# A change to a kernel

A Trainium2 kernel in raw Bass. Each change is traced through the code before it is run; then its result is given, and at the end why.

## The inputs

From the reference program:

~~~python
D_MODEL = 2048
BATCH = 1
SEQ = 256
DEPTH = 1
N_BRANCH = 4
MIX_W = D_MODEL // 4
POOL_GROUPS = 4
POOL_WINDOWS = (2, 4, 8, 16)
POOL_GC = MIX_W // POOL_GROUPS
POOL_OUT = D_MODEL // POOL_GROUPS
CONF_W = MIX_W
CONF_KERNEL = 31
SC_W = MIX_W
SC_KERNEL = 3
FN_GROUPS = 4
FN_GC = MIX_W // FN_GROUPS
OFF_A = 0
OFF_B = OFF_A + MIX_W
OFF_C = OFF_B + 2 * CONF_W
OFF_D = OFF_C + 3 * SC_W
OFF_G = OFF_D + MIX_W
N_IN = OFF_G + N_BRANCH * D_MODEL
N_GROUPS = 4
EXPERTS_PER_GROUP = 8
N_EXPERTS = N_GROUPS * EXPERTS_PER_GROUP
TOP_K = 2
D_EXPERT = D_MODEL // 4
EXPERT_BLOCK = 128
EPS = 1e-6
kernel_name = "hybrid_pool_conformer_shortconv_fnet_hmoe_adaln"
_drawn_inputs = setup_inputs
def setup_inputs(seed: int = 0) -> dict:
    key = jax.random.key(seed)
    ks = iter(jax.random.split(key, 32))
    L, D = DEPTH, D_MODEL
    def nrm(shape, scale):
        return jax.random.normal(next(ks), shape, jnp.float32) * scale
    return {
        "x": nrm((BATCH, SEQ, D), 1.0),
        "c": nrm((BATCH, D), 1.0),
        "ada_w": nrm((L, D, 6 * D), 0.5 * D ** -0.5),
        "ada_b": nrm((L, 6 * D), 0.01),
        "norm1_g": 1.0 + nrm((L, D), 0.02),
        "w_in": nrm((L, D, N_IN), D ** -0.5),
        "pool_w": nrm((L, POOL_GROUPS, POOL_GC, POOL_OUT), POOL_GC ** -0.5),
        "pool_scale": 1.0 + nrm((L, D), 0.02),
        "conf_dw_w": nrm((L, CONF_KERNEL, CONF_W), CONF_KERNEL ** -0.5),
        "conf_dw_b": nrm((L, CONF_W), 0.01),
        "conf_ln_g": 1.0 + nrm((L, CONF_W), 0.02),
        "conf_ln_b": nrm((L, CONF_W), 0.01),
        "conf_w_out": nrm((L, CONF_W, D), CONF_W ** -0.5),
        "sc_conv_w": nrm((L, SC_KERNEL, SC_W), SC_KERNEL ** -0.5),
        "sc_w_out": nrm((L, SC_W, D), SC_W ** -0.5),
        "fnet_w_out": nrm((L, MIX_W, D), MIX_W ** -0.5),
        "w_o": nrm((L, D, D), D ** -0.5),
        "norm2_g": 1.0 + nrm((L, D), 0.02),
        "rg_w": nrm((L, D, N_GROUPS), D ** -0.5),
        "rg_b": nrm((L, N_GROUPS), 0.01),
        "re_w": nrm((L, D, N_EXPERTS), D ** -0.5),
        "re_b": nrm((L, N_EXPERTS), 0.01),
        "exp_w1": nrm((L, N_EXPERTS, D, D_EXPERT), D ** -0.5),
        "exp_w3": nrm((L, N_EXPERTS, D, D_EXPERT), D ** -0.5),
        "exp_w2": nrm((L, N_EXPERTS, D_EXPERT, D), D_EXPERT ** -0.5),
        "final_g": 1.0 + nrm((D,), 0.02),
    }
def setup_inputs(seed=0):
    import zlib
    import numpy as np
    out = dict(_drawn_inputs(seed))
    spreads = {}
    factors = {'pool_scale': 16.62,
     'conf_dw_b': 8.0,
     'conf_ln_g': 21.099,
     'conf_ln_b': 34.809,
     'rg_b': 22.033,
     're_b': 30.777,
     'final_g': 7.459,
     'norm2_g': 4.314}
    for name, (base, spread) in spreads.items():
        noise = np.random.default_rng([zlib.crc32(name.encode()), seed]).standard_normal(out[name].shape)
        drawn = base * np.exp(spread * noise) if base else spread * noise
        out[name] = __import__('jax').numpy.asarray(drawn.astype(out[name].dtype))
    for name, factor in factors.items():
        out[name] = (out[name] * factor).astype(out[name].dtype)
    return out
~~~

## The kernel

This version passes the check below. Parts that the changes do not touch are left out, as marked.

~~~python
from contextlib import ExitStack
import concourse.bass as bass
from concourse import mybir
F32 = mybir.dt.float32
F32R = mybir.dt.float32r
BF16 = mybir.dt.bfloat16
I32 = mybir.dt.int32
ALU = mybir.AluOpType
ACT = mybir.ActivationFunctionType
AX_X = mybir.AxisListType.X
P = 128
D = 2048
S = 256
KT = D // P
TT = S // P
MIX = D // 4
MT = MIX // P
N_BRANCH = 4
GROUPS, PER_GROUP = 4, 8
NE = GROUPS * PER_GROUP
F = D // 4
FT = F // P
CONF_K, SC_K = 31, 3
EPS = 1e-6
POOL_WINDOWS = (2, 4, 8, 16)
OFF_A, OFF_B, OFF_C, OFF_D, OFF_G = 0, MIX, 3 * MIX, 6 * MIX, 7 * MIX
SLOT = 4096
N_SLOT = 7
W_SLOTS = 4
BW = 4
ADA = 5
H_HI = 6
AHEAD = 3
GATE_PIECES = KT // 2
ADA_FIRST = 4
HEAD = 3
PART = MIX
NWIN = 64
MAXWIN = S // NWIN
HALF = KT // 2
CHUNKS = 8
PAIRS = S * 2
PADDED = PAIRS + NWIN
MAXPASS = NE + (PAIRS - 1) // (NWIN + 1)
NPT = MAXPASS + 1
C_N1, C_ADA, C_N2 = 0, 16, 112
C_PS, C_DWB, C_LNG, C_LNB, C_SCW = 128, 144, 148, 152, 156
C_DW = 168
C_C = C_DW + CONF_K * MT
N_COL = C_C + KT
SH1, SC1, GT1, SH2, SC2, GT2 = range(6)
K_ID, K_ONE, K_TRI, K_IO8 = 0, 128, 256, 384
K_II, K_IDX, K_PASS = 400, 464, 465
N_KEEP = K_PASS + MAXPASS
N_MIXC = 1024 * 3 + 256
def build(nc, x, ada_w, w_in, pool_w, pool_scale, branch_w, w_o, rg_w, re_w, exp_w1, exp_w3, exp_w2, final_g,
          columns, router_b, keep_consts, mix_consts, iota_const, out):
    with ExitStack() as ctx:
        def sb(name, shape, dt=F32):
            return ctx.enter_context(nc.sbuf_tensor(name, shape, dt))
        def sem(name):
            return ctx.enter_context(nc.semaphore(name))
        base = (nc.sbuf_base + 31) // 32 * 32
        ring = sb("ring", [P, N_SLOT, SLOT])
        r_h = sb("r_h", [P, KT * S])
        r_b = sb("r_b", [P, KT * S])
        r_m = sb("r_m", [P, 4096 + 2048 + 2176 + 2048])
        r_c = sb("r_c", [P, N_MIXC])
        keep = sb("keep", [P, N_KEEP])
        col = sb("col", [P, N_COL])
        mod = sb("mod", [P, 6, KT])
# ... lines 72 to 75 left out
        def slot(s):
            return ring[:, s, :]
        hT = r_h[:, :].rearrange("p (c t) -> p c t", c=KT)
        x1 = r_h[:, :].rearrange("p (t d) -> p t d", t=TT)
# ... lines 80 to 91 left out
        diag = r_m[:, 8320:8320 + 2048].rearrange("p (c k) -> p c k", c=KT)
        acc = r_m[:, 8320:8320 + 2048]
        iota = r_m[:, 8320:8320 + 512]
        YS = r_m[:, 0:KT * PADDED].rearrange("p (c j) -> p c j", c=KT)
        e0 = KT * PADDED
        rw = r_m[:, e0:e0 + KT * 36].rearrange("p (c n) -> p c n", c=KT)
        silu_sb = r_m[:, e0 + 576:e0 + 832]
        logitT = r_m[0:36, e0 + 576:e0 + 832]
# ... lines 100 to 102 left out
        def at(name, shape, dt, offset):
            return nc.alloc_sbuf_tensor_at(name, shape, dt, offset=base + offset)
        def chunk(i):
            if i < 10:
                return ring[:, i // 2, (i % 2) * 2048:(i % 2 + 1) * 2048]
            return r_b[:, (i - 10) * 2048:(i - 9) * 2048]
# ... lines 109 to 117 left out
        y_sb = ring[:, 5, 1024:2048].rearrange("p (b n) -> p b n", b=2)
        xparts = at("xparts", [P, 3, TT, D], BF16, 90112)
        sel = r_c[:, 0:576].bitcast(BF16).rearrange("p (t j) -> p t j", t=TT)
        sel_e = r_c[:, 576:640].bitcast(BF16).rearrange("p (t n) -> p t n", t=TT)
        wT = r_c[:, 640:1664].rearrange("p (i t) -> p i t", i=4)
        hid = r_c[:, 1664:1920].rearrange("p (f n) -> p f n", f=FT)
        xs = r_c[:, 2176:2688].rearrange("p (c n) -> p c n", c=HALF)
        h_sb = r_m[:, e0:e0 + 512]
        selw = r_b[:, 1024:3072]
        fgrow = r_b[:, 2048:4096]
        squares = r_b[:, 0:2048]
        ident, ones, tri = keep[:, 0:128], keep[:, 128:256], keep[:, 256:384]
        io8 = keep[:, 384:400].rearrange("p (t e) -> p t e", t=TT)
        def head_w(i):
            return ring[:, i // 2, (i % 2) * 2048:(i % 2 + 1) * 2048].rearrange("p (k n) -> p k n", k=4)
# ... lines 133 to 142 left out
        ct = sb("ct", [32, 2, P])
        st = sb("st", [P, 3, NE])
        etab = sb("etab", [1, NPT], I32)
        otab = sb("otab", [1, NPT + 1], I32)
        ntab = sb("ntab", [1, 1], I32)
        ec = sb("ec", [32, 16])
        eh = sb("eh", [32, 3, MAXPASS])
        ps = ctx.enter_context(nc.psum_tensor("ps", [P, 8, 512], F32))
        def tiles(b, n=2):
            return ps[:, b:b + n, :].rearrange("p b (h t) -> p (b h) t", t=S)
# ... lines 153 to 208 left out
        logit_done = sem("logit_done")
# ... lines 210 to 214 left out
        start_done = sem("start_done")
        table_ready = sem("table_ready")
        selw_ready = sem("selw_ready")
        selw_t = sem("selw_t")
        wT_ready = sem("wT_ready")
        w13_in = [sem(f"w13_in{i}") for i in range(CHUNKS)]
        w2_in = [sem(f"w2_in{i}") for i in range(FT)]
        w13_used = sem("w13_used")
        w2_used = sem("w2_used")
# ... lines 224 to 228 left out
        turned = sem("turned")
        silu_done = sem("silu_done")
        hid_ready = sem("hid_ready")
        ye_copied = sem("ye_copied")
        ye_turned = sem("ye_turned")
        ye_saved = sem("ye_saved")
        parts_sub = sem("parts_sub")
        parts_act = sem("parts_act")
        col_done = sem("col_done")
        pass_hot = sem("pass_hot")
        pass_done = sem("pass_done")
        yT_done = sem("yT_done")
        yT_savedA = sem("yT_savedA")
        yT_savedV = sem("yT_savedV")
        comb_done = sem("comb_done")
        x2_ready = sem("x2_ready")
        sq_done = sem("sq_done")
        fin_ready = sem("fin_ready")
        fg_in = sem("fg_in")
# ... lines 248 to 260 left out
        UNIT_COLS = [OFF_B + MIX, OFF_B, OFF_C + MIX, OFF_C + 2 * MIX, OFF_C, OFF_D, OFF_A]
        N_UNIT = len(UNIT_COLS)
        Q_UNIT = 3
# ... lines 264 to 267 left out
        UNITS = N_UNIT + 16
        def u_bank(n):
            return 4 * (n % 2)
# ... lines 271 to 276 left out
        def _(sp):
# ... lines 278 to 384 left out
            def load_w2(e, f):
                sp.dma_start(chunk(CHUNKS + f),
                             e2_v[bass.ds(e, 1), :, f, :].rearrange("e p n -> (e p) n")
                             ).then_inc(w2_in[f], 16)
# ... lines 389 to 396 left out
                load_w2(0, q)
            sp.wait_ge(table_ready, 1)
            n_pass = sp.value_load(ntab[0:1, 0:1], min_val=NE, max_val=MAXPASS)
            sp.wait_ge(selw_t, 1)
            for q in range(2, 4):
                load_w2(0, q)
            with sp.Fori(1, MAXPASS) as p:
# ... lines 404 to 415 left out
            for f in range(FT):
                sp.wait_ge(w2_used, 4 * n_pass + f + 1)
                load_w2(last_e, f)
            sp.wait_ge(w2_used, 4 * n_pass + 8)
            sp.dma_start(fgrow, final_g.rearrange("(o d) -> o d", o=1).broadcast_to([P, D])).then_inc(fg_in, 16)
            for t in range(TT):
                sp.wait_ge(fin_ready, t + 1)
                sp.dma_start(out_v[:, t, :], slot(2)[:, t * D:(t + 1) * D]).then_inc(out_done, 16)
            sp.wait_ge(out_done, 32)
        @block.gpsimd
        def _(pool):
            pool.dma_start(r_c[:, :], mix_consts).then_inc(mixc_in, 16)
            pool.wait_ge(parts_act, 1)
            pool.wait_ge(h2_t, 8)
            nc.gpsimd.tensor_tensor(xn2, xn2, xparts[:, 0, :, :], ALU.subtract).then_inc(parts_sub, 1)
            pool.wait_ge(parts_act, 2)
            nc.gpsimd.tensor_tensor(xparts[:, 2, :, :], xn2, xparts[:, 1, :, :], ALU.subtract).then_inc(parts_sub, 1)
        @block.tensor
        def _(pe):
# ... lines 435 to 676 left out
                last = nc.tensor.transpose(ps[:, 1, t * 36:(t + 1) * 36], logitT[:, t * P:(t + 1) * P],
                                           ident[0:36, 0:36])
            last.then_inc(logit_t, 1)
            pe.wait_ge(mask_ready, 1)
            mall = ra[:, :, :, :].rearrange("p t g e -> p t (g e)")
            mm(ps[:, 1, 0:32], tri, mall[:, 0, :], start=True, stop=True)
            mm(ps[:, 1, 32:64], ones, mall[:, 0, :], start=True, stop=False)
# ... lines 684 to 690 left out
            pe.wait_ge(pass_hot, 1)
            mm(ps[0:1, 2, 0:MAXPASS], keep[0:32, K_IDX:K_IDX + 1], eh[:, 0, :], start=True, stop=True)
            mm(ps[0:1, 2, 64:64 + MAXPASS], ones[0:32, 0:1], eh[:, 1, :], start=True, stop=True)
            mm(ps[0:1, 2, 128:129], ones[0:32, 0:1], ct[:, 1, 0:1], start=True, stop=True).then_inc(pass_done, 1)
            gat = ps[:, 0, :].rearrange("p (c n) -> p c n", n=NWIN)
            def gather(half):
                for kk in range(HALF):
                    k = half * HALF + kk
                    for t in range(TT):
                        for i in range(3):
                            last = mm(gat[:, kk, :], xparts[:, i, t, k * P:(k + 1) * P], sel_e[:, t, :],
                                      start=(t == 0 and i == 0), stop=(t == TT - 1 and i == 2))
                last.then_inc(gathered, 1)
            def turn(p):
                pe.wait_ge(h_saved, p)
                h_f = h_sb.rearrange("p (q f) -> p f q", f=FT)
                for f in range(FT):
                    last = nc.tensor.transpose(ps[:, 1, f * P:(f + 1) * P], h_f[:, f, :], ident)
                last.then_inc(turned, 1)
            def second(p, start, end):
                if start == 0:
                    pe.wait_ge(hid_ready, p)
                    pe.wait_ge(ye_copied, 2 * p + 2)
                for f in range(start, end):
                    pe.wait_ge(w2_in[f], 16 * p)
                    for b in range(2):
                        for side in range(2):
                            q = 2 * b + side
                            last = mm(ps[side * NWIN:(side + 1) * NWIN, 4 + b, :], hid[:, f, :],
                                      chunk(CHUNKS + f)[:, q * MIX:(q + 1) * MIX],
                                      start=(f == 0), stop=(f == FT - 1))
                    last.then_inc(w2_used, 1)
            def turn_output(p, b):
                pe.wait_ge(ye_copied, 2 * p + b + 3)
                pe.wait_ge(ye_saved, 2 * p + b + 1)
                for c in range(4):
                    last = nc.tensor.transpose(ps[:, 6 + b, c * P:(c + 1) * P], y_sb[:, b, c * P:(c + 1) * P], ident)
                last.then_inc(ye_turned, 1)
            def first(p, with_second):
                for c in range(4):
                    if c % 2 == 0:
                        pe.wait_ge(xe_ready, 2 * p + c // 2 + 1)
                    for m in range(2):
                        pe.wait_ge(w13_in[2 * c + m], 16 * p + 16)
                    for kk in range(4):
                        k = 4 * c + kk
                        for m in range(2):
                            last = mm(ps[m * NWIN:(m + 1) * NWIN, 2, :], xe[:, k, :],
                                      chunk(2 * c + m)[:, kk * F:(kk + 1) * F],
                                      start=(k == 0), stop=(k == KT - 1))
                    last.then_inc(w13_used, 1)
                    if with_second and c == 0:
                        second(p, 0, 2)
                    if c == 1:
                        pe.wait_ge(sel_ready, p + 2)
                        pe.wait_ge(xe_ready, 2 * p + 2)
                        gather(0)
                        if with_second:
                            second(p, 2, 4)
                    if with_second and c == 2:
                        for b in range(2):
                            turn_output(p, b)
            pe.sem_inc(w13_used, 4)
            pe.sem_inc(w2_used, 8)
            pe.sem_inc(ye_turned, 2)
            pe.wait_ge(sel_ready, 1)
            pe.wait_ge(parts_sub, 2)
            gather(0)
            pe.wait_ge(xe_ready, 1)
            gather(1)
            pe.wait_ge(selw_ready, 1)
            for i in range(4):
                for t in range(TT):
                    last = nc.tensor.transpose(tiles(4)[:, i, t * P:(t + 1) * P],
                                               selw[:, t * PAIRS + i * P:t * PAIRS + (i + 1) * P], ident)
            last.then_inc(selw_t, 1)
            pe.wait_ge(wT_ready, 1)
            n_pass = pe.value_load(ntab[0:1, 0:1], min_val=NE, max_val=MAXPASS)
            first(0, False)
            with pe.Fori(1, MAXPASS) as p:
                with pe.If(p < n_pass):
                    pe.wait_ge(xe_ready, 2 * p + 1)
                    gather(1)
                    turn(p)
                    first(p, True)
            turn(n_pass)
            second(n_pass, 0, FT)
            for b in range(2):
                turn_output(n_pass, b)
            for i in range(4):
                b = 4 * (i % 2)
                if i == 0:
                    pe.wait_ge(yT_savedV, 1)
                if i >= 2:
                    pe.wait_ge(yT_savedA, i - 1)
                    pe.wait_ge(yT_savedV, i)
                for k in range(KT):
                    last = nc.tensor.transpose(ps[:, b + k // 4, (k % 4) * P:(k % 4 + 1) * P],
                                               YS[:, k, i * P:(i + 1) * P], ident)
                last.then_inc(yT_done, 1)
            yn = ring[:, 0:2, :].rearrange("p s (i d) -> p (s i) d", d=D)
            for t in range(TT):
                pe.wait_ge(yT_savedA, 3 + t if t == 0 else 4)
                pe.wait_ge(yT_savedV, 4 + t if t == 0 else 5)
                if t == 0:
                    pe.wait_ge(yT_savedA, 4)
                    pe.wait_ge(yT_savedV, 5)
                for n in range(4):
                    for i in range(4):
                        last = mm(ps[:, 4 * t + n, :], wT[:, i, t * P:(t + 1) * P], yn[:, i, n * MIX:(n + 1) * MIX],
                                  start=(i == 0), stop=(i == 3))
                    last.then_inc(comb_done, 1)
        @block.scalar
        def _(act):
            A = nc.scalar.activation
# ... lines 806 to 916 left out
                for k in (2 * b, 2 * b + 1):
                    A(h2T[:, k, :], tiles(b, 1)[:, k % 2, :], ACT.Identity, bias=mod[:, SH2, k:k + 1],
                      scale=scale2[:, k:k + 1]).then_inc(h2_ready, 1)
            act.wait_ge(r_ask, 1)
            A(r8[:, :, 1, 0:4], r8[:, :, 0, 0:4], ACT.Exp).then_inc(r_exp, 1)
            act.wait_ge(r_ask, 2)
            A(rs[:, 8, :], rs[:, 7, :], ACT.Exp).then_inc(r_exp, 1)
            act.wait_ge(parts_sub, 1)
            A(xparts[:, 1, :, :], xn2, ACT.Copy).then_inc(parts_act, 1)
            act.wait_ge(table_ready, 1)
            A(sel_e, sel[:, :, 0:NWIN], ACT.Copy).then_inc(sel_ready, 1)
            act.wait_ge(selw_t, 1)
            A(wT[:, :, :], tiles(4), ACT.Copy).then_inc(wT_ready, 1)
            def select(p):
                off = act.value_load(otab[0:1, bass.ds(p + 2, 1)], min_val=0, max_val=PAIRS)
                act.wait_ge(gathered, 2 * p + 2)
                A(sel_e, sel[:, :, bass.ds(off, NWIN)], ACT.Copy).then_inc(sel_ready, 1)
            def silu(p):
                act.wait_ge(turned, p)
                A(silu_sb.rearrange("p (f n) -> p f n", f=FT),
                  ps[:, 1, :].rearrange("p (f m n) -> p f m n", f=FT, m=2)[:, :, 0, :], ACT.Silu).then_inc(silu_done, 1)
            def copy_hidden(p):
                act.wait_ge(w13_used, 4 * p + 8)
                A(h_sb, ps[:, 2, :], ACT.Copy).then_inc(h_saved, 1)
            def copy_output(p, b):
                act.wait_ge(w2_used, 4 * p + 8)
                act.wait_ge(ye_saved, 2 * p + b + 1)
                A(y_sb[:, b, :], ps[:, 4 + b, :], ACT.Copy).then_inc(ye_copied, 1)
            n_pass = act.value_load(ntab[0:1, 0:1], min_val=NE, max_val=MAXPASS)
            act.sem_inc(ye_copied, 4)
            select(0)
            copy_hidden(0)
            with act.Fori(1, MAXPASS) as p:
                with act.If(p < n_pass):
                    select(p)
                    silu(p)
                    for b in range(2):
                        copy_output(p, b)
                    copy_hidden(p)
            silu(n_pass)
            for b in range(2):
                copy_output(n_pass, b)
            yn = ring[:, 0:2, :].rearrange("p s (i d) -> p (s i) d", d=D)
            for i in range(4):
                b = 4 * (i % 2)
                act.wait_ge(yT_done, i + 1)
                A(yn[:, i, 0:1024], ps[:, b:b + 2, :], ACT.Copy).then_inc(yT_savedA, 1)
            for t in range(TT):
                for n in range(4):
                    act.wait_ge(x2_ready, 4 * t + n + 1)
                    if t:
                        act.wait_ge(sq_done, 4 + n + 1)
                    A(squares[:, n * MIX:(n + 1) * MIX], x1[:, t, n * MIX:(n + 1) * MIX], ACT.Square,
# ... lines 970 to 973 left out
        def _(v):
            V = nc.vector
            steps = [0]
            def step(ins):
                steps[0] += 1
                ins.then_inc(chain_v, 1)
                v.wait_ge(chain_v, steps[0])
# ... lines 981 to 1147 left out
            def wo_low(y):
                q = (WO0 + y // 4) % W_SLOTS
                v.wait_ge(g_hi_done, 128 + y + 1)
                V.tensor_tensor(g_lo[:, q, (y % 4) * 1024:(y % 4 + 1) * 1024],
                                slot(q)[:, (y % 4) * 1024:(y % 4 + 1) * 1024], g_hi[y % 4].bitcast(F32),
                                ALU.subtract).then_inc(g_lo_done, 1)
# ... lines 1154 to 1168 left out
                wo_low(y)
            step(V.scalar_tensor_tensor(out=scale2[:, :], in0=mod[:, SC2, :], scalar=1.0, in1=col[:, C_N2:C_N2 + KT],
                                        op0=ALU.add, op1=ALU.mult))
            v.wait_ge(x_again, 16)
            v.wait_ge(row_saved, 2)
            for t in range(TT):
                for n in range(4):
# ... lines 1176 to 1251 left out
            for w in range(MAXWIN):
                step(V.tensor_scalar(ec[:, 2:3], ec[:, 1:2], float(w), None, ALU.add))
                step(V.tensor_scalar(ec[:, 3:4], ct[:, 1, 0:1], float(w), None, ALU.is_gt))
                step(V.tensor_scalar(ec[:, 4:5], ec[:, 0:1], float(w * NWIN), None, ALU.add))
                hot = eh[:, 2, :] if w else eh[:, 0, :]
                step(V.tensor_scalar(hot, passes, ec[:, 2:3], ec[:, 3:4], ALU.is_equal, ALU.mult))
                if w == 0:
                    step(V.tensor_scalar(eh[:, 1, :], hot, ec[:, 4:5], None, ALU.mult))
                else:
                    step(V.scalar_tensor_tensor(out=eh[:, 1, :], in0=hot, scalar=ec[:, 4:5], in1=eh[:, 1, :],
                                                op0=ALU.mult, op1=ALU.add))
                    step(V.tensor_tensor(eh[:, 0, :], eh[:, 0, :], hot, ALU.add))
            v.sem_inc(pass_hot, 1)
            mall = ra[:, :, :, :].rearrange("p t g e -> p t (g e)")
# ... lines 1266 to 1274 left out
            step(V.tensor_copy(etab[0:1, 0:MAXPASS], ps[0:1, 2, 0:MAXPASS]))
            step(V.tensor_copy(otab[0:1, 1:1 + MAXPASS], ps[0:1, 2, 64:64 + MAXPASS]))
            step(V.tensor_copy(ntab[:, :], ps[0:1, 2, 128:129]))
            v.wait_ge(iota_in, 48)
            for t in range(TT):
                step(V.tensor_scalar(sel[:, t, 0:PAIRS], iota, rs[:, 13, t:t + 1], None, ALU.is_equal))
                step(V.scalar_tensor_tensor(out=sel[:, t, 0:PAIRS], in0=iota, scalar=rs[:, 14, t:t + 1],
                                            in1=sel[:, t, 0:PAIRS], op0=ALU.is_equal, op1=ALU.add))
            step(V.memset(sel[:, :, PAIRS:PADDED], 0.0))
            v.sem_inc(table_ready, 1)
            v.wait_ge(parts_act, 2)
            v.wait_ge(parts_sub, 2)
            for t in range(TT):
                sw = selw[:, t * PAIRS:(t + 1) * PAIRS]
                sw2 = selw[:, (2 + t) * PAIRS:(3 + t) * PAIRS]
                step(V.tensor_scalar(sw, iota, rs[:, 13, t:t + 1], rs[:, 11, t:t + 1], ALU.is_equal, ALU.mult))
                step(V.tensor_scalar(sw2, iota, rs[:, 14, t:t + 1], rs[:, 12, t:t + 1], ALU.is_equal, ALU.mult))
                step(V.tensor_tensor(sw, sw, sw2, ALU.add))
            v.sem_inc(selw_ready, 1)
            gat = ps[:, 0, :].rearrange("p (c n) -> p c n", n=NWIN)
            def wide(ap, n):
                return ap.unsqueeze(2).broadcast_to([P, n, NWIN])
            def modulated(p, half):
                ks = slice(half * HALF, (half + 1) * HALF)
                v.wait_ge(gathered, 2 * p + half + 1)
                V.tensor_tensor(xs, gat, wide(scale2[:, ks], HALF), ALU.mult).then_inc(xe_step, 1)
                v.wait_ge(xe_step, 2 * p + half + 1)
                v.wait_ge(w13_used, 4 * p + 2 * half + 2)
                V.tensor_tensor(xe[:, ks, :], xs, wide(mod[:, SH2, ks], HALF), ALU.add).then_inc(xe_ready, 1)
            def save_output(p, off, b):
                v.wait_ge(ye_turned, 2 * p + b + 1)
                ks = slice(8 * b, 8 * b + 8)
                V.tensor_tensor(YS[:, ks, bass.ds(off, NWIN)].rearrange("p (m c) n -> p m c n", m=2),
                                ps[:, 6 + b, :].rearrange("p (c m n) -> p m c n", c=4, m=2),
                                mod[:, GT2, ks].rearrange("p (m c) -> p m c", m=2).unsqueeze(3)
                                .broadcast_to([P, 2, 4, NWIN]), ALU.mult).then_inc(ye_saved, 1)
            def hidden(p):
                v.wait_ge(silu_done, p)
                V.tensor_tensor(hid, silu_sb.rearrange("p (f n) -> p f n", f=FT),
                                ps[:, 1, :].rearrange("p (f m n) -> p f m n", f=FT, m=2)[:, :, 1, :], ALU.mult
                                ).then_inc(hid_ready, 1)
            v.sem_inc(ye_saved, 4)
            for half in range(2):
                modulated(0, half)
            n_pass = v.value_load(ntab[0:1, 0:1], min_val=NE, max_val=MAXPASS)
            modulated(1, 0)
            with v.Fori(1, MAXPASS) as p:
                with v.If(p < n_pass):
                    off = v.value_load(otab[0:1, bass.ds(p, 1)], min_val=0, max_val=PAIRS)
                    modulated(p, 1)
                    hidden(p)
                    modulated(p + 1, 0)
                    for b in range(2):
                        save_output(p, off, b)
            hidden(n_pass)
            last_off = v.value_load(otab[0:1, bass.ds(n_pass, 1)], min_val=0, max_val=PAIRS)
            for b in range(2):
                save_output(n_pass, last_off, b)
            v.wait_ge(ye_saved, 2 * n_pass + 4)
            v.sem_inc(yT_savedV, 1)
            yn = ring[:, 0:2, :].rearrange("p s (i d) -> p (s i) d", d=D)
            for i in range(4):
                b = 4 * (i % 2) + 2
                v.wait_ge(yT_done, i + 1)
                V.tensor_copy(yn[:, i, 1024:2048], ps[:, b:b + 2, :].rearrange("p b n -> p (b n)")).then_inc(yT_savedV, 1)
            v.wait_ge(fg_in, 16)
            def add_moe(t, n):
                v.wait_ge(comb_done, 4 * t + n + 1)
                x1n = x1[:, t, n * MIX:(n + 1) * MIX]
                V.tensor_tensor(x1n, x1n, ps[:, 4 * t + n, :], ALU.add).then_inc(x2_ready, 1)
            def last_norm(t):
                v.wait_ge(sq_done, 4 + 4 * (t + 1))
                r = stat[:, 16 + t:17 + t]
                step(V.tensor_reduce(r, stat[:, 8 + 4 * t:12 + 4 * t], AX_X, ALU.add))
                step(V.tensor_scalar(r, r, 1.0 / D, EPS, ALU.mult, ALU.add))
                V.reciprocal(r, r).then_inc(inv_ready, 1)
                v.wait_ge(root_done, 5 + t)
                V.scalar_tensor_tensor(out=slot(2)[:, t * D:(t + 1) * D], in0=x1[:, t, :], scalar=r,
                                       in1=fgrow, op0=ALU.mult, op1=ALU.mult).then_inc(fin_ready, 1)
            for n in range(4):
                add_moe(0, n)
            add_moe(1, 0)
            last_norm(0)
            for n in range(1, 4):
                add_moe(1, n)
            last_norm(1)
def constants():
    import numpy as np
    i = np.arange(P)
    keep = np.zeros((P, N_KEEP), np.float32)
    keep[:, 0:128] = np.eye(P)
    keep[:, 128:256] = 1.0
    keep[:, 256:384] = i[:, None] < i[None, :]
    keep[:, 384:400] = np.tile(np.arange(8), 2)
    keep[:, K_II:K_II + 64] = i[:, None] % 64 == np.arange(64)
    keep[:, K_IDX] = i
    keep[:, K_PASS:] = np.arange(MAXPASS)
    t = np.arange(S)
    pool = np.zeros((S, 4, S))
    for q, w in enumerate(POOL_WINDOWS):
        left = w // 2
        lo, hi = np.clip(t - left, 0, S), np.clip(t + w - left, 0, S)
        inside = (t[:, None] >= lo[None, :]) & (t[:, None] < hi[None, :])
        pool[:, q, :] = inside / (hi - lo)[None, :] - np.eye(S)
    a = 2 * np.pi * (np.outer(t, t) % S) / S
    norm = 1 / np.sqrt(S * P)
    pos = np.concatenate([np.cos(a), np.sin(a)], 1) * norm
    b = 2 * np.pi * (np.outer(i, i) % P) / P
    ch = np.concatenate([np.cos(b), -np.sin(b)], 1)
    halves = lambda m: m.reshape(2, P, -1).transpose(1, 0, 2).reshape(P, -1)
    mix = np.concatenate([halves(pool.reshape(S, -1)), halves(pos), ch], 1).astype(np.float32)
    iota = np.tile(np.arange(512, dtype=np.float32), (P, 1))
    return keep, np.ascontiguousarray(mix), iota
_INS = ["x", "ada_w", "w_in", "pool_w", "pool_scale", "branch_w", "w_o", "rg_w", "re_w", "exp_w1", "exp_w3", "exp_w2",
# ... lines 1389 to 1391 left out
    def tall(a):
        return np.asarray(a).reshape(-1, P).T
    def wide(a):
        return np.asarray(a).reshape(P, -1)
# ... lines 1396 to 1403 left out
    return np.ascontiguousarray(np.concatenate(parts, axis=1))
def kernel(**inputs):
# ... lines 1406 to 1415 left out
    for name in _INS:
# ... lines 1417 to 1421 left out
        args.append(nc.dram_tensor(f"in_{name}", a.shape, _mybir.dt.from_np(a.dtype), kind="ExternalInput").ap())
    for name, a in zip(("keep_consts", "mix_consts", "iota_const"), constants()):
        arrays[f"in_{name}"] = a
        args.append(nc.dram_tensor(f"in_{name}", a.shape, _mybir.dt.from_np(a.dtype), kind="ExternalInput").ap())
    args.append(nc.dram_tensor("out_0", (S, D), F32, kind="ExternalOutput").ap())
# ... lines 1427 to 1430 left out
~~~

## The check

Each version is built for the chip and then run in the instruction-level simulator with its race detector on. The run must end, and the outputs must be finite and agree with the reference within bounds. A version can fail by a data race, a semaphore race, a deadlock, NaN or inf, wrong values, a read of memory that it has not written, or a refusal by the build. The simulator fills memory that was never written with NaN and refuses most reads of bytes that still belong to an earlier tile.

## Change 1, to the kernel above

~~~diff
--- before.py
+++ after.py
@@ -51,7 +51,8 @@
 SH1, SC1, GT1, SH2, SC2, GT2 = range(6)
 K_ID, K_ONE, K_TRI, K_IO8 = 0, 128, 256, 384
 K_II, K_IDX, K_PASS = 400, 464, 465
-N_KEEP = K_PASS + MAXPASS
+K_IO = K_PASS + MAXPASS
+N_KEEP = K_IO + NWIN
 N_MIXC = 1024 * 3 + 256
 def build(nc, x, ada_w, w_in, pool_w, pool_scale, branch_w, w_o, rg_w, re_w, exp_w1, exp_w3, exp_w2, final_g,
           columns, router_b, keep_consts, mix_consts, iota_const, out):
@@ -92,8 +93,15 @@
         diag = r_m[:, 8320:8320 + 2048].rearrange("p (c k) -> p c k", c=KT)
         acc = r_m[:, 8320:8320 + 2048]
         iota = r_m[:, 8320:8320 + 512]
-        YS = r_m[:, 0:KT * PADDED].rearrange("p (c j) -> p c j", c=KT)
-        e0 = KT * PADDED
+        e0 = 9216
+        pair_win = r_m[:, 0:256].rearrange("p (t m j) -> p t m j", t=TT, m=2)
+        pair_wT = r_m[:, 256:512]
+        pass_n = r_m[:, 512:512 + MAXPASS]
+        fgrow = r_m[:, 1024:3072]
+        gt2row = r_m[:, 6144:7168].rearrange("p (b n) -> p b n", b=2)
+        diag2 = r_m[:, 4096:6144].rearrange("p (c k) -> p c k", c=KT)
+        selw = r_m[:, 7168:7168 + TT * PADDED].rearrange("p (t j) -> p t j", t=TT)
+        selw2 = r_m[:, 4096:4096 + TT * PAIRS].rearrange("p (t j) -> p t j", t=TT)
         rw = r_m[:, e0:e0 + KT * 36].rearrange("p (c n) -> p c n", c=KT)
         silu_sb = r_m[:, e0 + 576:e0 + 832]
         logitT = r_m[0:36, e0 + 576:e0 + 832]
@@ -119,12 +127,9 @@
         xparts = at("xparts", [P, 3, TT, D], BF16, 90112)
         sel = r_c[:, 0:576].bitcast(BF16).rearrange("p (t j) -> p t j", t=TT)
         sel_e = r_c[:, 576:640].bitcast(BF16).rearrange("p (t n) -> p t n", t=TT)
-        wT = r_c[:, 640:1664].rearrange("p (i t) -> p i t", i=4)
         hid = r_c[:, 1664:1920].rearrange("p (f n) -> p f n", f=FT)
         xs = r_c[:, 2176:2688].rearrange("p (c n) -> p c n", c=HALF)
         h_sb = r_m[:, e0:e0 + 512]
-        selw = r_b[:, 1024:3072]
-        fgrow = r_b[:, 2048:4096]
         squares = r_b[:, 0:2048]
         ident, ones, tri = keep[:, 0:128], keep[:, 128:256], keep[:, 256:384]
         io8 = keep[:, 384:400].rearrange("p (t e) -> p t e", t=TT)
@@ -146,7 +151,7 @@
         otab = sb("otab", [1, NPT + 1], I32)
         ntab = sb("ntab", [1, 1], I32)
         ec = sb("ec", [32, 16])
-        eh = sb("eh", [32, 3, MAXPASS])
+        eh = sb("eh", [32, 4, MAXPASS])
         ps = ctx.enter_context(nc.psum_tensor("ps", [P, 8, 512], F32))
         def tiles(b, n=2):
             return ps[:, b:b + n, :].rearrange("p b (h t) -> p (b h) t", t=S)
@@ -215,7 +220,12 @@
         start_done = sem("start_done")
         table_ready = sem("table_ready")
         selw_ready = sem("selw_ready")
-        selw_t = sem("selw_t")
+        diag2_ready = sem("diag2_ready")
+        gt2_row = sem("gt2_row")
+        gt2_saved = sem("gt2_saved")
+        pass_n_ready = sem("pass_n_ready")
+        win_ready = sem("win_ready")
+        win_turned = sem("win_turned")
         wT_ready = sem("wT_ready")
         w13_in = [sem(f"w13_in{i}") for i in range(CHUNKS)]
         w2_in = [sem(f"w2_in{i}") for i in range(FT)]
@@ -229,19 +239,14 @@
         turned = sem("turned")
         silu_done = sem("silu_done")
         hid_ready = sem("hid_ready")
-        ye_copied = sem("ye_copied")
-        ye_turned = sem("ye_turned")
         ye_saved = sem("ye_saved")
+        added = sem("added")
         parts_sub = sem("parts_sub")
         parts_act = sem("parts_act")
         col_done = sem("col_done")
         pass_hot = sem("pass_hot")
         pass_done = sem("pass_done")
-        yT_done = sem("yT_done")
-        yT_savedA = sem("yT_savedA")
-        yT_savedV = sem("yT_savedV")
         comb_done = sem("comb_done")
-        x2_ready = sem("x2_ready")
         sq_done = sem("sq_done")
         fin_ready = sem("fin_ready")
         fg_in = sem("fg_in")
@@ -397,7 +402,10 @@
                 load_w2(0, q)
             sp.wait_ge(table_ready, 1)
             n_pass = sp.value_load(ntab[0:1, 0:1], min_val=NE, max_val=MAXPASS)
-            sp.wait_ge(selw_t, 1)
+            sp.wait_ge(parts_sub, 2)
+            sp.wait_ge(parts_act, 2)
+            sp.wait_ge(logit_done, 1)
+            sp.dma_start(fgrow, final_g.rearrange("(o d) -> o d", o=1).broadcast_to([P, D])).then_inc(fg_in, 16)
             for q in range(2, 4):
                 load_w2(0, q)
             with sp.Fori(1, MAXPASS) as p:
@@ -416,8 +424,6 @@
             for f in range(FT):
                 sp.wait_ge(w2_used, 4 * n_pass + f + 1)
                 load_w2(last_e, f)
-            sp.wait_ge(w2_used, 4 * n_pass + 8)
-            sp.dma_start(fgrow, final_g.rearrange("(o d) -> o d", o=1).broadcast_to([P, D])).then_inc(fg_in, 16)
             for t in range(TT):
                 sp.wait_ge(fin_ready, t + 1)
                 sp.dma_start(out_v[:, t, :], slot(2)[:, t * D:(t + 1) * D]).then_inc(out_done, 16)
@@ -677,6 +683,13 @@
                 last = nc.tensor.transpose(ps[:, 1, t * 36:(t + 1) * 36], logitT[:, t * P:(t + 1) * P],
                                            ident[0:36, 0:36])
             last.then_inc(logit_t, 1)
+            pe.wait_ge(diag2_ready, 1)
+            for b in range(2):
+                for side in range(2):
+                    o = 4 * (2 * b + side)
+                    last = mm(ps[side * NWIN:(side + 1) * NWIN, 4 + b, :], ones[:, 0:NWIN], diag2[:, o:o + 4, :],
+                              start=True, stop=True)
+            last.then_inc(gt2_row, 1)
             pe.wait_ge(mask_ready, 1)
             mall = ra[:, :, :, :].rearrange("p t g e -> p t (g e)")
             mm(ps[:, 1, 0:32], tri, mall[:, 0, :], start=True, stop=True)
@@ -691,6 +704,7 @@
             pe.wait_ge(pass_hot, 1)
             mm(ps[0:1, 2, 0:MAXPASS], keep[0:32, K_IDX:K_IDX + 1], eh[:, 0, :], start=True, stop=True)
             mm(ps[0:1, 2, 64:64 + MAXPASS], ones[0:32, 0:1], eh[:, 1, :], start=True, stop=True)
+            mm(ps[:, 2, 192:192 + MAXPASS], ones[0:32, :], eh[:, 3, :], start=True, stop=True)
             mm(ps[0:1, 2, 128:129], ones[0:32, 0:1], ct[:, 1, 0:1], start=True, stop=True).then_inc(pass_done, 1)
             gat = ps[:, 0, :].rearrange("p (c n) -> p c n", n=NWIN)
             def gather(half):
@@ -710,7 +724,7 @@
             def second(p, start, end):
                 if start == 0:
                     pe.wait_ge(hid_ready, p)
-                    pe.wait_ge(ye_copied, 2 * p + 2)
+                    pe.wait_ge(added, 4 * p + 1)
                 for f in range(start, end):
                     pe.wait_ge(w2_in[f], 16 * p)
                     for b in range(2):
@@ -720,12 +734,24 @@
                                       chunk(CHUNKS + f)[:, q * MIX:(q + 1) * MIX],
                                       start=(f == 0), stop=(f == FT - 1))
                     last.then_inc(w2_used, 1)
-            def turn_output(p, b):
-                pe.wait_ge(ye_copied, 2 * p + b + 3)
+            def turn_weights(p):
+                pe.wait_ge(win_ready, p)
+                pe.wait_ge(wT_ready, p)
+                for t in range(TT):
+                    last = nc.tensor.transpose(ps[:, 3, t * P:(t + 1) * P],
+                                               pair_win[:, t, :, :].rearrange("p m j -> p (m j)"), ident)
+                last.then_inc(win_turned, 1)
+            def combine(p, i):
+                t, b = i // 2, i % 2
                 pe.wait_ge(ye_saved, 2 * p + b + 1)
-                for c in range(4):
-                    last = nc.tensor.transpose(ps[:, 6 + b, c * P:(c + 1) * P], y_sb[:, b, c * P:(c + 1) * P], ident)
-                last.then_inc(ye_turned, 1)
+                if i == 0:
+                    pe.wait_ge(wT_ready, p + 1)
+                pe.wait_ge(added, 4 * p + i)
+                for side in range(2):
+                    half = slice(side * NWIN, (side + 1) * NWIN)
+                    last = mm(ps[:, (6, 4)[b] + side, :], pair_wT[half, t * P:(t + 1) * P], y_sb[half, b, :],
+                              start=True, stop=True)
+                last.then_inc(comb_done, 1)
             def first(p, with_second):
                 for c in range(4):
                     if c % 2 == 0:
@@ -747,24 +773,17 @@
                         gather(0)
                         if with_second:
                             second(p, 2, 4)
-                    if with_second and c == 2:
-                        for b in range(2):
-                            turn_output(p, b)
+                    if with_second and c >= 2:
+                        for i in range(2):
+                            combine(p, 2 * (c - 2) + i)
             pe.sem_inc(w13_used, 4)
             pe.sem_inc(w2_used, 8)
-            pe.sem_inc(ye_turned, 2)
+            pe.sem_inc(comb_done, 4)
             pe.wait_ge(sel_ready, 1)
             pe.wait_ge(parts_sub, 2)
             gather(0)
             pe.wait_ge(xe_ready, 1)
             gather(1)
-            pe.wait_ge(selw_ready, 1)
-            for i in range(4):
-                for t in range(TT):
-                    last = nc.tensor.transpose(tiles(4)[:, i, t * P:(t + 1) * P],
-                                               selw[:, t * PAIRS + i * P:t * PAIRS + (i + 1) * P], ident)
-            last.then_inc(selw_t, 1)
-            pe.wait_ge(wT_ready, 1)
             n_pass = pe.value_load(ntab[0:1, 0:1], min_val=NE, max_val=MAXPASS)
             first(0, False)
             with pe.Fori(1, MAXPASS) as p:
@@ -772,34 +791,13 @@
                     pe.wait_ge(xe_ready, 2 * p + 1)
                     gather(1)
                     turn(p)
+                    turn_weights(p)
                     first(p, True)
             turn(n_pass)
+            turn_weights(n_pass)
             second(n_pass, 0, FT)
-            for b in range(2):
-                turn_output(n_pass, b)
             for i in range(4):
-                b = 4 * (i % 2)
-                if i == 0:
-                    pe.wait_ge(yT_savedV, 1)
-                if i >= 2:
-                    pe.wait_ge(yT_savedA, i - 1)
-                    pe.wait_ge(yT_savedV, i)
-                for k in range(KT):
-                    last = nc.tensor.transpose(ps[:, b + k // 4, (k % 4) * P:(k % 4 + 1) * P],
-                                               YS[:, k, i * P:(i + 1) * P], ident)
-                last.then_inc(yT_done, 1)
-            yn = ring[:, 0:2, :].rearrange("p s (i d) -> p (s i) d", d=D)
-            for t in range(TT):
-                pe.wait_ge(yT_savedA, 3 + t if t == 0 else 4)
-                pe.wait_ge(yT_savedV, 4 + t if t == 0 else 5)
-                if t == 0:
-                    pe.wait_ge(yT_savedA, 4)
-                    pe.wait_ge(yT_savedV, 5)
-                for n in range(4):
-                    for i in range(4):
-                        last = mm(ps[:, 4 * t + n, :], wT[:, i, t * P:(t + 1) * P], yn[:, i, n * MIX:(n + 1) * MIX],
-                                  start=(i == 0), stop=(i == 3))
-                    last.then_inc(comb_done, 1)
+                combine(n_pass, i)
         @block.scalar
         def _(act):
             A = nc.scalar.activation
@@ -917,6 +915,8 @@
                 for k in (2 * b, 2 * b + 1):
                     A(h2T[:, k, :], tiles(b, 1)[:, k % 2, :], ACT.Identity, bias=mod[:, SH2, k:k + 1],
                       scale=scale2[:, k:k + 1]).then_inc(h2_ready, 1)
+            act.wait_ge(gt2_row, 1)
+            A(gt2row, ps[:, 4:6, :], ACT.Copy).then_inc(gt2_saved, 1)
             act.wait_ge(r_ask, 1)
             A(r8[:, :, 1, 0:4], r8[:, :, 0, 0:4], ACT.Exp).then_inc(r_exp, 1)
             act.wait_ge(r_ask, 2)
@@ -925,8 +925,7 @@
             A(xparts[:, 1, :, :], xn2, ACT.Copy).then_inc(parts_act, 1)
             act.wait_ge(table_ready, 1)
             A(sel_e, sel[:, :, 0:NWIN], ACT.Copy).then_inc(sel_ready, 1)
-            act.wait_ge(selw_t, 1)
-            A(wT[:, :, :], tiles(4), ACT.Copy).then_inc(wT_ready, 1)
+            act.sem_inc(wT_ready, 1)
             def select(p):
                 off = act.value_load(otab[0:1, bass.ds(p + 2, 1)], min_val=0, max_val=PAIRS)
                 act.wait_ge(gathered, 2 * p + 2)
@@ -938,32 +937,24 @@
             def copy_hidden(p):
                 act.wait_ge(w13_used, 4 * p + 8)
                 A(h_sb, ps[:, 2, :], ACT.Copy).then_inc(h_saved, 1)
-            def copy_output(p, b):
-                act.wait_ge(w2_used, 4 * p + 8)
-                act.wait_ge(ye_saved, 2 * p + b + 1)
-                A(y_sb[:, b, :], ps[:, 4 + b, :], ACT.Copy).then_inc(ye_copied, 1)
+            def copy_weights(p):
+                act.wait_ge(win_turned, p + 1)
+                act.wait_ge(comb_done, 4 * p)
+                A(pair_wT, ps[:, 3, 0:S], ACT.Copy).then_inc(wT_ready, 1)
             n_pass = act.value_load(ntab[0:1, 0:1], min_val=NE, max_val=MAXPASS)
-            act.sem_inc(ye_copied, 4)
             select(0)
             copy_hidden(0)
             with act.Fori(1, MAXPASS) as p:
                 with act.If(p < n_pass):
                     select(p)
                     silu(p)
-                    for b in range(2):
-                        copy_output(p, b)
+                    copy_weights(p)
                     copy_hidden(p)
             silu(n_pass)
-            for b in range(2):
-                copy_output(n_pass, b)
-            yn = ring[:, 0:2, :].rearrange("p s (i d) -> p (s i) d", d=D)
-            for i in range(4):
-                b = 4 * (i % 2)
-                act.wait_ge(yT_done, i + 1)
-                A(yn[:, i, 0:1024], ps[:, b:b + 2, :], ACT.Copy).then_inc(yT_savedA, 1)
+            copy_weights(n_pass)
             for t in range(TT):
                 for n in range(4):
-                    act.wait_ge(x2_ready, 4 * t + n + 1)
+                    act.wait_ge(added, 4 * n_pass + 2 + 2 * t + n // 2)
                     if t:
                         act.wait_ge(sq_done, 4 + n + 1)
                     A(squares[:, n * MIX:(n + 1) * MIX], x1[:, t, n * MIX:(n + 1) * MIX], ACT.Square,
@@ -1169,6 +1160,8 @@
                 wo_low(y)
             step(V.scalar_tensor_tensor(out=scale2[:, :], in0=mod[:, SC2, :], scalar=1.0, in1=col[:, C_N2:C_N2 + KT],
                                         op0=ALU.add, op1=ALU.mult))
+            V.tensor_tensor(diag2, ident.unsqueeze(1).broadcast_to([P, KT, P]),
+                            mod[:, GT2, :].unsqueeze(2).broadcast_to([P, KT, P]), ALU.mult).then_inc(diag2_ready, 1)
             v.wait_ge(x_again, 16)
             v.wait_ge(row_saved, 2)
             for t in range(TT):
@@ -1253,12 +1246,16 @@
                 step(V.tensor_scalar(ec[:, 2:3], ec[:, 1:2], float(w), None, ALU.add))
                 step(V.tensor_scalar(ec[:, 3:4], ct[:, 1, 0:1], float(w), None, ALU.is_gt))
                 step(V.tensor_scalar(ec[:, 4:5], ec[:, 0:1], float(w * NWIN), None, ALU.add))
+                step(V.tensor_scalar(ec[:, 5:6], ct[:, 0, 0:1], -float(w * NWIN), None, ALU.add))
                 hot = eh[:, 2, :] if w else eh[:, 0, :]
                 step(V.tensor_scalar(hot, passes, ec[:, 2:3], ec[:, 3:4], ALU.is_equal, ALU.mult))
                 if w == 0:
                     step(V.tensor_scalar(eh[:, 1, :], hot, ec[:, 4:5], None, ALU.mult))
+                    step(V.tensor_scalar(eh[:, 3, :], hot, ec[:, 5:6], None, ALU.mult))
                 else:
                     step(V.scalar_tensor_tensor(out=eh[:, 1, :], in0=hot, scalar=ec[:, 4:5], in1=eh[:, 1, :],
+                                                op0=ALU.mult, op1=ALU.add))
+                    step(V.scalar_tensor_tensor(out=eh[:, 3, :], in0=hot, scalar=ec[:, 5:6], in1=eh[:, 3, :],
                                                 op0=ALU.mult, op1=ALU.add))
                     step(V.tensor_tensor(eh[:, 0, :], eh[:, 0, :], hot, ALU.add))
             v.sem_inc(pass_hot, 1)
@@ -1275,6 +1272,7 @@
             step(V.tensor_copy(etab[0:1, 0:MAXPASS], ps[0:1, 2, 0:MAXPASS]))
             step(V.tensor_copy(otab[0:1, 1:1 + MAXPASS], ps[0:1, 2, 64:64 + MAXPASS]))
             step(V.tensor_copy(ntab[:, :], ps[0:1, 2, 128:129]))
+            step(V.tensor_copy(pass_n, ps[:, 2, 192:192 + MAXPASS]))
             v.wait_ge(iota_in, 48)
             for t in range(TT):
                 step(V.tensor_scalar(sel[:, t, 0:PAIRS], iota, rs[:, 13, t:t + 1], None, ALU.is_equal))
@@ -1282,15 +1280,13 @@
                                             in1=sel[:, t, 0:PAIRS], op0=ALU.is_equal, op1=ALU.add))
             step(V.memset(sel[:, :, PAIRS:PADDED], 0.0))
             v.sem_inc(table_ready, 1)
-            v.wait_ge(parts_act, 2)
-            v.wait_ge(parts_sub, 2)
-            for t in range(TT):
-                sw = selw[:, t * PAIRS:(t + 1) * PAIRS]
-                sw2 = selw[:, (2 + t) * PAIRS:(3 + t) * PAIRS]
+            v.wait_ge(gt2_saved, 1)
+            for t in range(TT):
+                sw, sw2 = selw[:, t, 0:PAIRS], selw2[:, t, :]
                 step(V.tensor_scalar(sw, iota, rs[:, 13, t:t + 1], rs[:, 11, t:t + 1], ALU.is_equal, ALU.mult))
                 step(V.tensor_scalar(sw2, iota, rs[:, 14, t:t + 1], rs[:, 12, t:t + 1], ALU.is_equal, ALU.mult))
                 step(V.tensor_tensor(sw, sw, sw2, ALU.add))
-            v.sem_inc(selw_ready, 1)
+            step(V.memset(selw[:, :, PAIRS:PADDED], 0.0))
             gat = ps[:, 0, :].rearrange("p (c n) -> p c n", n=NWIN)
             def wide(ap, n):
                 return ap.unsqueeze(2).broadcast_to([P, n, NWIN])
@@ -1301,19 +1297,32 @@
                 v.wait_ge(xe_step, 2 * p + half + 1)
                 v.wait_ge(w13_used, 4 * p + 2 * half + 2)
                 V.tensor_tensor(xe[:, ks, :], xs, wide(mod[:, SH2, ks], HALF), ALU.add).then_inc(xe_ready, 1)
-            def save_output(p, off, b):
-                v.wait_ge(ye_turned, 2 * p + b + 1)
-                ks = slice(8 * b, 8 * b + 8)
-                V.tensor_tensor(YS[:, ks, bass.ds(off, NWIN)].rearrange("p (m c) n -> p m c n", m=2),
-                                ps[:, 6 + b, :].rearrange("p (c m n) -> p m c n", c=4, m=2),
-                                mod[:, GT2, ks].rearrange("p (m c) -> p m c", m=2).unsqueeze(3)
-                                .broadcast_to([P, 2, 4, NWIN]), ALU.mult).then_inc(ye_saved, 1)
+            slots = keep[:, K_IO:K_IO + NWIN].unsqueeze(1).broadcast_to([P, 2, NWIN])
+            def window(p, off):
+                v.wait_ge(win_turned, p)
+                for t in range(TT):
+                    last = V.scalar_tensor_tensor(out=pair_win[:, t, :, :], in0=slots, scalar=pass_n[:, bass.ds(p - 1, 1)],
+                                                  in1=selw[:, t, bass.ds(off, NWIN)].unsqueeze(1)
+                                                  .broadcast_to([P, 2, NWIN]), op0=ALU.is_lt, op1=ALU.mult)
+                last.then_inc(win_ready, 1)
+            def save_output(p, b):
+                v.wait_ge(w2_used, 4 * p + 8)
+                v.wait_ge(comb_done, 4 * p)
+                V.tensor_tensor(y_sb[:, b, :], ps[:, 4 + b, :], gt2row[:, b, :], ALU.mult).then_inc(ye_saved, 1)
+            def add_moe(p, i):
+                t, b = i // 2, i % 2
+                v.wait_ge(comb_done, 4 * p + i + 1)
+                x1n = x1[:, t, 2 * b * MIX:(2 * b + 2) * MIX]
+                V.tensor_tensor(x1n, x1n, ps[:, (6, 4)[b]:(6, 4)[b] + 2, :].rearrange("p b n -> p (b n)"), ALU.add
+                                ).then_inc(added, 1)
             def hidden(p):
                 v.wait_ge(silu_done, p)
                 V.tensor_tensor(hid, silu_sb.rearrange("p (f n) -> p f n", f=FT),
                                 ps[:, 1, :].rearrange("p (f m n) -> p f m n", f=FT, m=2)[:, :, 1, :], ALU.mult
                                 ).then_inc(hid_ready, 1)
-            v.sem_inc(ye_saved, 4)
+            v.sem_inc(added, 5)
+            v.sem_inc(ye_saved, 2)
+            v.sem_inc(win_turned, 1)
             for half in range(2):
                 modulated(0, half)
             n_pass = v.value_load(ntab[0:1, 0:1], min_val=NE, max_val=MAXPASS)
@@ -1321,27 +1330,22 @@
             with v.Fori(1, MAXPASS) as p:
                 with v.If(p < n_pass):
                     off = v.value_load(otab[0:1, bass.ds(p, 1)], min_val=0, max_val=PAIRS)
+                    window(p, off)
                     modulated(p, 1)
                     hidden(p)
                     modulated(p + 1, 0)
                     for b in range(2):
-                        save_output(p, off, b)
+                        save_output(p, b)
+                    for i in range(4):
+                        add_moe(p, i)
+            last_off = v.value_load(otab[0:1, bass.ds(n_pass, 1)], min_val=0, max_val=PAIRS)
+            window(n_pass, last_off)
             hidden(n_pass)
-            last_off = v.value_load(otab[0:1, bass.ds(n_pass, 1)], min_val=0, max_val=PAIRS)
             for b in range(2):
-                save_output(n_pass, last_off, b)
-            v.wait_ge(ye_saved, 2 * n_pass + 4)
-            v.sem_inc(yT_savedV, 1)
-            yn = ring[:, 0:2, :].rearrange("p s (i d) -> p (s i) d", d=D)
+                save_output(n_pass, b)
             for i in range(4):
-                b = 4 * (i % 2) + 2
-                v.wait_ge(yT_done, i + 1)
-                V.tensor_copy(yn[:, i, 1024:2048], ps[:, b:b + 2, :].rearrange("p b n -> p (b n)")).then_inc(yT_savedV, 1)
+                add_moe(n_pass, i)
             v.wait_ge(fg_in, 16)
-            def add_moe(t, n):
-                v.wait_ge(comb_done, 4 * t + n + 1)
-                x1n = x1[:, t, n * MIX:(n + 1) * MIX]
-                V.tensor_tensor(x1n, x1n, ps[:, 4 * t + n, :], ALU.add).then_inc(x2_ready, 1)
             def last_norm(t):
                 v.wait_ge(sq_done, 4 + 4 * (t + 1))
                 r = stat[:, 16 + t:17 + t]
@@ -1351,13 +1355,8 @@
                 v.wait_ge(root_done, 5 + t)
                 V.scalar_tensor_tensor(out=slot(2)[:, t * D:(t + 1) * D], in0=x1[:, t, :], scalar=r,
                                        in1=fgrow, op0=ALU.mult, op1=ALU.mult).then_inc(fin_ready, 1)
-            for n in range(4):
-                add_moe(0, n)
-            add_moe(1, 0)
-            last_norm(0)
-            for n in range(1, 4):
-                add_moe(1, n)
-            last_norm(1)
+            for t in range(TT):
+                last_norm(t)
 def constants():
     import numpy as np
     i = np.arange(P)
@@ -1368,7 +1367,8 @@
     keep[:, 384:400] = np.tile(np.arange(8), 2)
     keep[:, K_II:K_II + 64] = i[:, None] % 64 == np.arange(64)
     keep[:, K_IDX] = i
-    keep[:, K_PASS:] = np.arange(MAXPASS)
+    keep[:, K_PASS:K_IO] = np.arange(MAXPASS)
+    keep[:, K_IO:] = np.arange(NWIN)
     t = np.arange(S)
     pool = np.zeros((S, 4, S))
     for q, w in enumerate(POOL_WINDOWS):
~~~

### Trace

1. The diff in order.
   - Constants: `K_IO = 504`, `N_KEEP = 568`, since `MAXPASS = 32 + 511//65 = 39`.
   - `r_m` views: `YS` goes and `e0 = 9216` stays. New are `pair_win` 0–256, `pair_wT` 256–512, `pass_n` 512–551, `fgrow` 1024–3072, `diag2` 4096–6144, `selw2` 4096–5120, `gt2row` 6144–7168 and `selw` 7168–8320.
   - `wT` and the `r_b` forms of `selw` and `fgrow` go. `eh` gains a fourth plane.
   - Semaphores: seven out, seven in.
   - SP: the `fgrow` load moves ahead of the passes.
   - PE: a gt2 broadcast in banks 4–5, a `pass_n` matmul in bank 2, `turn_weights` in bank 3, and `combine` in banks 6–7 and 4–5.
   - ACT: the `gt2row` copy, `copy_weights`, and new waits before the squares.
   - V: `diag2`, `eh[:, 3]`, `pass_n`, padded `selw`, `window`, `save_output` and `add_moe` per pass.
   - Constants in `keep` are extended.

2. Layout. `selw` ends at 7168 + 2·576 = 8320, exactly where `iota` starts. `iota` ends at 8832, below `e0`. `selw2` shares bytes with `diag2`, but V waits `gt2_saved` first. That follows ACT's copy, which follows the PE's `gt2_row`, so the PE has finished reading `diag2`. The overlap closes.

3. Space. Growth is 64·4 bytes in `keep` and 39·4 in `eh`, 412 bytes. Printed tensors come to 114688 + 16384·2 + 41472 + 13312 + 2272 + 1232 + 384 + 1024 + 384 + 160 + 164 + 4 + 64 + 624 = 208552 bytes. The Trainium skill gives about 208 KiB usable, leaving about 4,300 for tensors in left-out lines. That total cannot be formed.

4. Is `fgrow` loaded over live bytes? It waits `table_ready`, `parts_sub` 2, `parts_act` 2 and `logit_done`. `xn2`'s last printed reader is the second pool subtract, which `parts_sub` 2 covers. Chunks 10–11 (`r_b`) follow the same waits, replacing `selw_t`; nothing else now puts `selw` in `r_b`. V waits `fg_in` 16 before `last_norm`.

5. `diag2` is written right after `scale2`, before `v.wait_ge(x_again, 16)` and `row_saved`. Could `r_m` 4096–6144 still be read by the PE for the last w_o products? The view definitions and `wo_products` are left out, so the occupant is unknown. `mod[:, GT2, :]` must be complete here as well; `save_mod` is left out, while `scale2` reads `mod[:, SC2, :]` at the same place. Neither point can be carried to a fault.

6. gt2 matmuls: `ones[:, 0:64]` against `diag2[:, o:o+4, :]` gives 64 rows by 512 columns, each row holding gt2 for quarter q = 2b + side. `second` uses the same layout for partitions and bank 4 + b. The two sides occupy different quadrants, so `start=True` on one does not clear the other. Banks 4–5 were last read for `h2T`, and the logits needed all of `h2T`. ACT waits `gt2_row` before `r_ask`, while the PE issues these matmuls right after `logit_t` and needs only `diag2_ready`, so no cycle forms.

7. `pass_n`: lhsT `ones[0:32, :]`, rhs `eh[:, 3, :]`, out [128, 39] at columns 192–231. The other groups use 0–39, 64–103 and 128. Clearing bits does not clear data, and no group accumulates, so all survive. The `pass_done` increment sits on the last matmul, and matmuls complete in order. The value is `hot * (ct0 - 64w)`, the pairs left in that window, if `ct[:, 0]` is the count; the code filling `ct` is left out. An empty expert gives 0 and masks all slots.

8. `window(p)`: `slots < pass_n[p-1]` times `selw` at `off = otab[p]`. `otab` is stored shifted by one, so index p holds pass p−1's offset and `pass_n[p-1]` matches it. Largest index is 38 of 39. Largest offset is 512, and 512 + 64 = 576 is inside `selw`, whose tail is memset and stepped. The pointer scalar has a register offset; the Trainium skill does not say whether that form builds.

9. `turn_weights` transposes [128 tokens, 128 (m j)] into bank 3, giving weights duplicated on partitions 0–63 and 64–127. In `combine`, `pair_wT[half]` and `y_sb[half]` start on the same partition. The two row tiles write different banks (base and base + 1), avoiding the collision the Trainium skill describes for row tiles in one bank.

10. Semaphores at p = 1. `win_turned` is preset to 1 and `window(1)` waits 1. `win_ready` becomes 1 and `turn_weights(1)` waits 1, with `wT_ready` preset to 1. `win_turned` becomes 2, and `copy_weights(1)` waits 2 and `comb_done` 4, preset to 4. `wT_ready` becomes 2, which `combine(1,0)` waits for. The PE's increment cannot replace V's preset, since it needs `win_ready`, which follows that preset on V.

11. `added` is preset to 5; after `add_moe(p,i)` it is 4p+i+2. `second(1)` waits 5. `combine(p,i)` waits 4p+i, meaning the add two places earlier: i = 0 waits for the prior i = 2 (banks 6–7), and i = 1 for the prior i = 3 (banks 4–5). At p = 20, `second` waits 81, which is 4·19+3+2, the final add of pass 19. Banks 4–5 are therefore free.

12. `ye_saved` is 2p+b+1 after each save. `combine(p,1)` overwrites banks 4–5 only at 2p+2, after both were read. `save_output` waits `comb_done` 4p before overwriting `y_sb`, and `w2_used` 4p+8, which is 8 + 4p. `copy_weights` likewise waits `comb_done` 4p before replacing `pair_wT`.

13. Deadlock on a middle pass? V runs `window`, `modulated(p,1)`, `hidden`, `modulated(p+1,0)` (needs c = 1 done, `w13_used` 4p+6), the saves, then the adds. The PE reaches `combine(p,0)` after c = 2, needing only the saves. `combine(p,2)` needs `add_moe(p,0)`, which needs `combine(p,0)`. The order is acyclic.

14. Same-engine reads: `x1` is added across passes on V. `add_moe(p,i)` waits `comb_done`, whose `combine` waited an `added` value past the same slice's previous add, so there is an explicit wait between them. `added` for i = 0..3 orders the rest.

15. The end. ACT waits `added >= 4n+2+2t+n'//2`, exactly the value after `add_moe` for that half. `last_norm(0)` waits `sq_done` 8. `squares` overwrites chunk 10 only after `second(n_pass)`. V now does both norms after all adds; ACT needs only `added` and `inv_ready` in the lines shown, so nothing blocks. The `yT_*` waits fall with the `yn` buffers they guarded.

16. Forecast. The counts, banks and offsets close by printed lines, with no fault established. The riskiest new access is the early `diag2` write, whose readers are closed by `diag2_ready` and `gt2_saved`; its earlier occupant is in left-out lines, leaving a race as the main residual risk. The dynamic pointer scalar comes next. A pass is expected.

Verdict before the run: it passes the check (chance of passing: 66 in 100).

### Result

The version passed the check.

## Why change 1 passed

A near version failed with a data race:

~~~text
PsumBankConflict: PSUM bank conflict (core 0): Activation READ(ps) and the earlier PE WRITE(ps) both use PSUM bank 3, partitions 0-31, and nothing orders them: the earlier instruction is PE instruction #2901 and engine Activation is only synchronized with PE instructions through #2899.
Prior Instruction I-3788 :  PE Matmult out=[dt.float32@ps_set+1664:[[4096, 128], [1, 128]]] in=[dt.float32@keep_set:[[568, 128], [1, 128]], dt.float32@r_m_set+128:[[10368, 128], [1, 128]]] start_tensor_calc=True stop_tensor_calc=True is_transpose=True tile_size=(128, 128) tile_position=(0, 0)  update:S[win_turned]++1
[cut]
~~~

From that version to this one:

~~~diff
--- before.py
+++ after.py
@@ -939,5 +939,5 @@
                 A(h_sb, ps[:, 2, :], ACT.Copy).then_inc(h_saved, 1)
             def copy_weights(p):
-                act.wait_ge(win_turned, p)
+                act.wait_ge(win_turned, p + 1)
                 act.wait_ge(comb_done, 4 * p)
                 A(pair_wT, ps[:, 3, 0:S], ACT.Copy).then_inc(wT_ready, 1)
~~~

The place that the near version breaks is ACT's read of bank 3 in `copy_weights`. `turn_weights(p)` writes `ps[:, 3, t * P:(t + 1) * P]` twice and increments `win_turned` on the second transpose. V presets the semaphore with `v.sem_inc(win_turned, 1)`, so pass p's transposes raise it to p + 1. `act.wait_ge(win_turned, p + 1)` therefore covers the transposes it reads.

The near version waits for p. At p = 1 the preset alone meets that; on later passes the previous pass's transposes do. The other wait, `act.wait_ge(comb_done, 4 * p)`, concerns only earlier combines.

The message names an Activation READ and PE #2901 in bank 3. #2901 writes at 1664 = 3·512 + 128, reads `r_m` + 128 and updates `win_turned`, so it is the t = 1 transpose. Activation is ordered only through #2899, likely the last transpose of `turn(p)`, reached through `turned` in `silu`. The trip is not printed.

The reverse order holds too: `pe.wait_ge(wT_ready, p)`, with `act.sem_inc(wT_ready, 1)` as preset, keeps the next transposes behind the previous copy.

The deciding rule is in the message and the Trainium skill's PSUM page: two engines on one bank and quadrant need a semaphore between them.

The trace in hindsight. The forecast was right. Step 10 decided it: it counts `win_turned` from preset 1 to 2, and `copy_weights(1)` waiting for 2, the line the near version alters. It does not say which conflict that wait prevents.

Step 13 is false in "needing only the saves": `combine(p,0)` waits `ye_saved` 2p + 1, `wT_ready` p + 1 and `added` 4p. The order stays acyclic, because `copy_weights(p)` needs only the transposes and earlier combines.

Step 15 is false in "ACT needs only `added` and `inv_ready` in the lines shown": those lines show ACT waiting on `added` and, for t = 1, on `sq_done` (`act.wait_ge(sq_done, 4 + n + 1)`), and they print no ACT wait on `inv_ready`.

Steps 3, 5 and 7 leaned on left-out lines. The result settles for this check that the tensors fit, that the `diag2` write races with nothing in the run, and that step 8's pointer scalar with a register offset builds. On the chip: not run.

To carry over. When a semaphore is preset so that one engine can wait for the previous trip, count the preset into every other engine's wait on it: a reader of the current trip's PSUM transposes needs p + 1, not p.
